# A change to a kernel

A Trainium2 kernel in raw Bass. Each change is traced through the code before it is run; then its result is given, and at the end why.

## The inputs

From the reference program:

~~~python
D_MODEL = 1024
BATCH = 1
SEQ = 512
DEPTH = 2
N_MEM = 256
EPS = 1e-6
HEAD_DIM = 128
RET_HEADS = D_MODEL // (2 * HEAD_DIM)
RET_DK = HEAD_DIM
RET_DV = HEAD_DIM
RET_CHUNK = 128
ROPE_BASE = 10000.0
HG_HEADS = D_MODEL // (2 * HEAD_DIM)
HG_DK = HEAD_DIM
HG_DV = HEAD_DIM
HG_CHUNK = 64
F_FLOOR = 1e-6
DSA_HEADS = D_MODEL // HEAD_DIM
DSA_HD = HEAD_DIM
DSA_BRANCHES = ((128, 1), (512, 4), (2048, 16))
DSA_BLOCK = 128
REL_BUCKETS = 32
REL_MAX_DIST = 2048
XA_HEADS = 4
XA_HD = D_MODEL // XA_HEADS
D_FF = ((8 * D_MODEL // 3 + 127) // 128) * 128
CONV_W = 3
N_EVEN = (DEPTH + 1) // 2
N_ODD = DEPTH // 2
EV_SIZES = (RET_HEADS * RET_DK, RET_HEADS * RET_DK, RET_HEADS * RET_DV, RET_HEADS * RET_DV,
            HG_HEADS * HG_DK, HG_HEADS * HG_DK, HG_HEADS * HG_DV, HG_HEADS * HG_DV)
EV_IN = sum(EV_SIZES)
EV_OUT = RET_HEADS * RET_DV + HG_HEADS * HG_DV
OD_IN = 3 * DSA_HEADS * DSA_HD
OD_OUT = DSA_HEADS * DSA_HD
HEAD_DIM_2 = 64
D_ATTN = D_MODEL // 2
def setup_inputs(seed=0):
    out = dict(first_inputs(seed))
    for name, value in second_inputs(seed + 1).items():
        if name != "x":
            out[name + "_2"] = value
    return out
def setup_inputs(seed=0):
    import zlib
    import numpy as np
    out = dict(_drawn_inputs(seed))
    spreads = {}
    factors = {'ev_ret_norm_g': 3.48,
     'ev_hg_norm_g': 3.3,
     'od_q_norm_g': 8.0,
     'od_k_norm_g': 8.0,
     'xa_norm_g': 8.0,
     'xa_mem_norm_g': 6.813,
     'xa_q_norm_g': 8.0,
     'xa_k_norm_g': 8.0,
     'ffn_conv_b': 4.454,
     'q_norm_g_2': 21.444,
     'k_norm_g_2': 8.0,
     'norm_ffn_g_2': 3.242,
     'pool_scale_2': 3.101}
    for name, (base, spread) in spreads.items():
        noise = np.random.default_rng([zlib.crc32(name.encode()), seed]).standard_normal(out[name].shape)
        drawn = base * np.exp(spread * noise) if base else spread * noise
        out[name] = jnp.asarray(drawn.astype(out[name].dtype))
    for name, factor in factors.items():
        out[name] = (out[name] * factor).astype(out[name].dtype)
    return out
~~~

## The kernel

This version passes the check below. Parts that the changes do not touch are left out, as marked.

~~~python
import contextlib
import math
import numpy as np
import concourse.bass as bass
from concourse import mybir
F32 = mybir.dt.float32
F32R = mybir.dt.float32r
I32 = mybir.dt.int32
ALU = mybir.AluOpType
ACT = mybir.ActivationFunctionType
AX = mybir.AxisListType
P = 128
S = 512
M = 256
D = 1024
KT = D // P
ST = S // P
FT = 22
# ... lines 19 to 21 left out
UNIT = 2048
# ... lines 23 to 32 left out
for _name, _n in (("mix", KT), ("q", 1), ("k", 1), ("cw", 6), ("ps", KT), ("ffn", KT)):
    P2[_name] = (sum(n for _, n in P2.values()), _n)
P2_N = sum(n for _, n in P2.values())
UNITS_1 = (70, 66)
# ... lines 37 to 43 stand in the diff
    return order[:first + 7] + order[first + 8:first + 12] + order[first + 7:first + 8] + order[first + 12:]
LOADS_1 = _behind(_behind(ORDER_1 + tuple(range(len(ORDER_1), sum(UNITS_1))), 20), UNITS_1[0] + 16)
ORDER_2 = (0, 2, 4, 1, 3, 9, 5, 6, 7, 8, 11, 12, 13, 14, 10, 15)
# ... lines 47 to 53 left out
CHAIN_2, CHAIN_P = 128, 0
# ... lines 55 to 91 left out
class Pos:
    def __init__(self):
        self.base, self.off = 0, 0
    @property
    def v(self):
        return self.base + self.off
    @property
    def p(self):
        return self.off % 2
# ... lines 101 to 103 left out
class Counts:
    def __init__(self, eng, chain_sem=None):
        self.eng, self.sem = eng, chain_sem
        self.job = Pos()
        self.unit = Pos()
        self.piece = Pos()
        self.ar = Pos()
        self.sq = Pos()
        self.stat = Pos()
        self.bc = Pos()
        self.nrm = Pos()
        self.rw = Pos()
        self.sm = Pos()
        self.row = Pos()
        self.lay = Pos()
        self.hd = Pos()
        self.mg = Pos()
# ... lines 121 to 130 stand in the diff
        self.eng.wait_ge(self.sem, self.chain.v)
    @contextlib.contextmanager
    def repeat(self, n, **per):
        before = {k: (pos.base, pos.off) for k, pos in self.all.items()}
        with self.eng.Fori(0, n) as i:
            for k, pos in self.all.items():
                if per.get(k, 0):
                    pos.base = pos.base + i * per[k]
            yield i
        for k, (base, off) in before.items():
            pos = self.all[k]
            grew = pos.off - off
            assert grew in (0, per.get(k, 0)), (k, grew, per.get(k, 0))
            pos.base, pos.off = base, off + n * grew
    def layers(self, n, **per):
        before = {k: (pos.base, pos.off) for k, pos in self.all.items()}
        for i in range(n):
            for k, pos in self.all.items():
                pos.base, pos.off = before[k][0] + i * per.get(k, 0), before[k][1]
            yield i
            for k, (base, off) in before.items():
                grew = self.all[k].off - off
                assert i == n - 1 or grew in (0, per.get(k, 0)), (k, grew, per.get(k, 0))
def program(nc, a, out, scratch):
    ctx = contextlib.ExitStack()
    with ctx:
        WS_T = 44
        base = (nc.sbuf_base + 31) // 32 * 32
        ws = ctx.enter_context(nc.sbuf_tensor("ws", [P, WS_T, S], F32))
        assert nc.sbuf_base - base == WS_T * S * 4
        wsr = nc.alloc_sbuf_tensor_at("wsr", [P, WS_T, S], F32R, offset=base)
        def sb(name, shape, dt=F32):
            return ctx.enter_context(nc.sbuf_tensor(name, shape, dt))
        def sem(name):
            return ctx.enter_context(nc.semaphore(name))
        x = sb("x", [P, KT, S])
        hH = sb("hH", [P, KT, S], F32R)
# ... lines 168 to 174 stand in the diff
        ident = sb("ident", [P, P])
        ones = sb("ones", [P, P])
        causal = sb("causal", [P, P])
        hmask = sb("hmask", [P, 6, P])
        hmask_at = nc.sbuf_base - 6 * P * 4
        rbt = hmask[:, 0:4, :].rearrange("p a b -> p (a b)")
        par1 = sb("par1", [P, 2, P1_N])
        parx = sb("parx", [P, PX_N])
        par2 = sb("par2", [P, 3, P2_N])
# ... lines 184 to 186 left out
        fb = sb("fb", [8, 3])
        fbc = sb("fbc", [8, 1])
        halves = sb("halves", [P, 2])
        neghalf = sb("neghalf", [P, 1])
# ... lines 191 to 198 left out
        tick = sb("tick", [P, 4])
# ... lines 200 to 202 left out
        G = ctx.enter_context(nc.psum_tensor("G", [P, 4, S], F32))
        psS = ctx.enter_context(nc.psum_tensor("psS", [P, 2, S], F32))
        psT = ctx.enter_context(nc.psum_tensor("psT", [P, 2, S], F32))
# ... lines 206 to 224 left out
        at = 0
# ... lines 226 to 232 left out
        mH = [wsr[:, at:at + 4, :].rearrange("p a b -> p (a b)").rearrange("p (k c) -> p k c", c=M) for at in MH]
        mL = [wsr[:, at:at + 4, :].rearrange("p a b -> p (a b)").rearrange("p (k c) -> p k c", c=M) for at in ML]
        xv = flat(MV, 4).rearrange("p (t c) -> p t c", c=D)
        xpt = flat(XPT, 4).rearrange("p (h k q) -> p h k q", h=2, k=2)
        ov = flat(OV, 8).rearrange("p (t c) -> p t c", c=D)
# ... lines 238 to 243 stand in the diff
        bm = ws[0:8, 27:29, :].rearrange("p a b -> p (a b)")[:, 0:E_W]
        bs = ws[0:8, 35:37, :].rearrange("p a b -> p (a b)")[:, 0:E_W]
        raw_in = [sem("raw_in0"), sem("raw_in1")]
        wh_ready, wl_ready = sem("wh_ready"), sem("wl_ready")
        job_done, job_free, piece_done = sem("job_done"), sem("job_free"), sem("piece_done")
# ... lines 249 to 253 left out
        taps_ready, prod_ready = sem("taps_ready"), sem("prod_ready")
# ... lines 255 to 281 left out
        bias_sub, bias_exp, bias_sum, bias_ln, bias_row, bias_out = (
            sem("bias_sub"), sem("bias_exp"), sem("bias_sum"), sem("bias_ln"),
            sem("bias_row"), sem("bias_out"))
# ... lines 285 to 290 stand in the diff
        JOBS_ALL = sum(JOBS_1) + 2 * JOBS_2
        def col1(l, name, i, n=1):
            o = P1[name][0] + i
            return par1[:, l, o:o + n]
        def colx(name, i, n=1):
            o = PX[name][0] + i
            return parx[:, o:o + n]
# ... lines 298 to 304 stand in the diff
        def _(sp):
            half = UNIT // 2
            def load_x(m):
# ... lines 308 to 310 left out
            sp.dma_start(raw[:, 0, 0:half], a["units"][0][:, 0:half]).then_inc(half_in, 16)
            load_x(1)
            sp.dma_start(raw[:, 0, half:UNIT], a["units"][0][:, half:UNIT]).then_inc(raw_in[0], 16)
            load_x(2)
            load_x(3)
            sp.dma_start(raw[:, 1, :], a["units"][1]).then_inc(raw_in[1], 16)
            for dst, s_ in ((parx[:], a["parx"]), (par2[:], a["par2"]), (fb[:], a["fb"]),
                            (causal[:], a["causal"]), (hmask[:], a["hg_masks"])):
                sp.dma_start(dst, s_).then_inc(par_in, 16)
            for n in range(2, sum(UNITS_1)):
                sp.wait_ge(wl_ready, n - 1)
                sp.dma_start(raw[:, n % 2, :], a["units"][LOADS_1[n]]).then_inc(raw_in[n % 2], 16)
            for l in range(2):
                first = l * UNITS_2 + sum(UNITS_1)
# ... lines 325 to 348 left out
        def _(pe):
# ... lines 350 to 373 left out
            def plain(op, w=S, operand=None):
                take_unit()
                take_job()
                end_job(two_tiles(op, range(KT), w=w, operand=operand))
                c.unit.off += 1
# ... lines 379 to 388 left out
            def normed(k):
                pe.wait_ge(nl_ready, c.nrm.v + k + 1)
# ... lines 391 to 458 left out
            def residual(op, pieces=None, mem=False, operand=None, begun=None, final=False):
                for jj in range(4):
# ... lines 461 to 467 left out
                    else:
                        take_job()
                        for n, kts in enumerate(pieces):
                            take_unit()
                            mm = two_tiles(op, kts, first=n == 0, last=n == len(pieces) - 1,
                                           operand=operand if jj == 0 else None)
# ... lines 474 to 481 left out
            def first_jobs(spread_out=True, halves_in=False, keys=False):
                def first(k):
                    if halves_in and k == 4:
                        take_unit()
                    pe.wait_ge(rl_ready, c.rw.v + k + 1)
                    if k == KT - 1:
                        total()
                def second(k):
                    if k == 2 and spread_out:
                        spread()
                    elif k == 4 and keys:
                        stats("half", 0, npairs=1)
                if halves_in:
                    pe.wait_ge(w0_ready, 1)
                    take_job()
                    end_job(two_tiles(h_op, range(KT), operand=first))
                    c.unit.off += 1
                else:
                    plain(h_op, operand=first)
                c.rw.off += 8
                plain(h_op, operand=second)
            def attention(rows, nk, probs, score, pv, per_job, scores_read, l, keys_read, fill):
# ... lines 504 to 506 left out
                for s_ in range(rows + PV_LAG):
# ... lines 508 to 517 left out
                    if r >= ST - 1:
                        h, part = (r + 1) // ST - 1, (r + 1) % ST
# ... lines 520 to 547 left out
            h_op, a_op = (hH, hL), (aH, aL)
# ... lines 549 to 551 left out
            cv_op = (wsr[:, CC:CC + 2, :], wsr[:, CB:CB + 2, :])
            xo_op = (wsr[:, XOH:XOH + KT, :], wsr[:, XOL:XOL + KT, :])
            mg_op = (wsr[:, MGH:MGH + KT, :], wsr[:, MGL:MGL + KT, :])
            at_op = (wsr[:, FQ:FQ + 4, :], wsr[:, FK:FK + 4, :])
            def stored(jobs):
                def operand(k):
# ... lines 558 to 563 stand in the diff
                    plain(h_op)
                    plain(h_op)
                def hidden(k):
                    if k % 2 == 0:
                        pe.wait_ge(ffn_ready, c.hd.v + (k // 2 + 2))
                residual(a_op, operand=hidden, pieces=(range(0, 8), range(8, 16), range(16, 22)), final=final)
                c.hd.off += FT // 2
# ... lines 571 to 573 left out
            def bias_rows(part):
                if part == 0:
                    pe.wait_ge(b33_in, 32)
                    pe.wait_ge(b33_mask, 1)
                    pe.wait_ge(ms_ready, c.stat.v)
# ... lines 579 to 586 left out
            for l in range(2):
# ... lines 588 to 740 left out
                else:
# ... lines 742 to 801 left out
                    def pv(h, kt, q0, q1):
                        return pe.matmul(G[:, 1 + 2 * (h % 2), q0 * P:q1 * P], ov[:, kt, h * P:h * P + P],
                                         opt[:, h % 2, kt, q0 * P:q1 * P], start=(kt == 0), stop=(kt == q1 - 1),
                                         skip_group_check=True)
# ... lines 806 to 874 left out
                def pv(h, t, kt, q0, q1):
# ... lines 876 to 895 left out
            for l in c.layers(2, **LAYER):
# ... lines 897 to 978 left out
                before = c.job.v
# ... lines 980 to 1022 left out
                for jj, bank in enumerate((None, psS, psT, None)):
                    if bank is None:
                        take_job()
                    for t in range(2):
                        o = 2 * jj + t
                        dst = G[:, c.job.p * 2 + t, :] if bank is None else bank[:, t, :]
# ... lines 1029 to 1036 left out
                pe.wait_ge(cvl_ready, c.lay.v - 3)
# ... lines 1038 to 1051 left out
                def merged(k):
                    if k % 2 == 0:
                        pe.wait_ge(mgl_ready, c.mh.v + (k // 2 + 1))
# ... lines 1055 to 1061 stand in the diff
            activation = nc.scalar.activation
            def split(done=job_done, count=None):
                g = c.unit
                act.wait_ge(raw_in[g.p], (g.base + (g.off - g.p)) * 8 + 16)
                if count is not None:
                    act.wait_ge(done, count)
                activation(wH[:, g.p, :], raw[:, g.p, :], ACT.Copy).then_inc(wh_ready, 1)
                g.off += 1
            def step(read=None, unit=True):
                act.wait_ge(job_done, c.job.v + 1)
                g = G[:, c.job.p * 2:c.job.p * 2 + 2, :]
                if read:
                    read(g)
                c.job.off += 1
                if unit:
                    split(job_done, c.job.v)
# ... lines 1078 to 1099 left out
            def residual(pieces=False, mem=None, gain=None, begun=False, final=False):
# ... lines 1101 to 1157 left out
            def ffn(l, gain, final=False):
                def pair_step(i):
# ... lines 1160 to 1168 left out
                    else:
                        act.wait_ge(job_free, c.job.v + 3)
                        activation(sq[:, 0], tn[:], ACT.Silu).then_inc(act_g, 1)
                        c.job.off += 1
                        split(job_done, c.job.v)
                    if l is not None:
                        act.wait_ge(taps_ready, c.hd.v + 1)
                        activation(sq[:, 0], sq[:, 0], ACT.Gelu_apprx_tanh).then_inc(act_g, 1)
                    act.wait_ge(prod_ready, c.hd.v + 1)
                    activation(aH[:, bass.ds(i * 2, 2), :], sq[:, 1], ACT.Copy).then_inc(ffn_h, 1)
                    c.job.off += 1
                    c.hd.off += 1
                    split(job_done, c.job.v)
# ... lines 1182 to 1187 stand in the diff
                act.wait_ge(x_in[m], 16)
                for k in (2 * m, 2 * m + 1):
                    activation(hH[:, k, :], x[:, k, :], ACT.Identity, scale=col1(0, "mix", k)).then_inc(rh_ready, 1)
                    c.rw.off += 1
            act.wait_ge(consts, 5)
            activation(rden[:, 0:1], neghalf[:], ACT.Identity)
# ... lines 1194 to 1196 left out
            activation(wH[:, 0, 0:half], raw[:, 0, 0:half], ACT.Copy).then_inc(w0_round, 1)
# ... lines 1198 to 1200 left out
            act.wait_ge(raw_in[0], 16)
            activation(wH[:, 0, half:UNIT], raw[:, 0, half:UNIT], ACT.Copy).then_inc(wh_ready, 1)
# ... lines 1203 to 1335 left out
            for l in c.layers(2, chain=2, **LAYER):
# ... lines 1337 to 1415 left out
                act.wait_ge(cv_ready, c.lay.v - 3)
                activation(wsr[:, CC:CC + 2, :], ws[:, CX:CX + 2, :], ACT.Copy).then_inc(cvh_ready, 1)
# ... lines 1418 to 1421 left out
                for jj in range(4):
                    step(unit=jj % 2 == 1)
                    act.wait_ge(mg_ready, c.mg.v + (5 + jj))
                    activation(wsr[:, MGH + 2 * jj:MGH + 2 * jj + 2, :], ws[:, MG + 2 * jj:MG + 2 * jj + 2, :], ACT.Copy)\
                        .then_inc(mgh_ready, 1)
# ... lines 1427 to 1433 stand in the diff
            V = nc.vector
            def split():
                g = c.unit
                dve.wait_ge(wh_ready, g.v + 1)
                V.tensor_tensor(wL[:, g.p, :], raw[:, g.p, :], wH[:, g.p, :].bitcast(F32), ALU.subtract)\
                    .then_inc(wl_ready, 1)
                g.off += 1
            def split_part(q):
                g = c.unit
                if q == 0:
                    dve.wait_ge(wh_ready, g.v + 1)
                at = slice(q * 512, q * 512 + 512)
                ins = V.tensor_tensor(wL[:, g.p, at], raw[:, g.p, at], wH[:, g.p, at].bitcast(F32), ALU.subtract)
                if q == 3:
                    ins.then_inc(wl_ready, 1)
                    g.off += 1
            def step(read=None, unit=True, act_too=False):
                dve.wait_ge(job_done, c.job.v + 1)
                if act_too:
                    dve.wait_ge(act_read, c.ar.v + 1)
                    c.ar.off += 1
                g = G[:, c.job.p * 2:c.job.p * 2 + 2, :]
                if read:
                    read(g)
                else:
                    dve.wait_ge(job_free, c.job.v + 2)
                    V.memset(tick[:, 0:1], 0.0).then_inc(job_free, 1)
                c.job.off += 1
                if unit:
                    split()
# ... lines 1464 to 1480 left out
            def rstd(pairs, cols, count):
                c.sq.off += pairs
                dve.wait_ge(sq_used, c.sq.v)
                V.tensor_scalar(ms[:, 0:cols], st[:, 0:cols], 1.0 / count, EPS, ALU.mult, ALU.add).then_inc(ms_ready, 1)
                c.stat.off += 1
                dve.wait_ge(rs_ready, c.stat.v)
            def fold(m):
                a_, b_ = (c.sq.off + m) % 2, (c.sq.off + m + 1) % 2
# ... lines 1489 to 1528 left out
            def spread_rms():
                dve.wait_ge(rb_ready, c.bc.v)
                c.link(V.tensor_copy(rbt, psT[:, (c.bc.off - 1) % 2, :]))
# ... lines 1532 to 1538 left out
            def scaled(dst):
                def read(g):
                    V.tensor_tensor(dst, g, rb_pair, ALU.mult).then_inc(job_free, 1)
                return read
            def columns(first, n=ST):
                wait(dve, rb_ready, c.bc.v - 1)
                V.tensor_copy(wide[:, c.bc.p, 0:n], rsb[:, first:first + n]).then_inc(cols_ready, 1)
                c.bc.off += 1
# ... lines 1547 to 1570 left out
            def residual(pieces=False, mem=None, gain=None, begun=False, final=False):
                for jj in range(4):
# ... lines 1573 to 1578 left out
                    def add(g):
                        V.tensor_tensor(x[:, 2 * jj:2 * jj + 2, :], x[:, 2 * jj:2 * jj + 2, :], g, ALU.add)\
                            .then_inc(job_free, 1)
# ... lines 1582 to 1637 left out
            def ffn(l, gain, before=None, final=False):
                def pair_step(i):
# ... lines 1640 to 1651 left out
                    dve.wait_ge(ffn_ready, c.hd.v + 1)
                    step(scaled(sq[:, 1]), unit=False)
                    dve.wait_ge(act_g, c.hd.v + 1)
                    dve.wait_ge(job_free, c.job.v + 2)
                    V.tensor_tensor(sq[:, 1], sq[:, 1], sq[:, 0], ALU.mult).then_inc(prod_ready, 1)
# ... lines 1657 to 1660 left out
                spread_rms()
                dve.wait_ge(job_free, c.job.v + 2)
                V.memset(tick[:, 0:1], 0.0)
                per_chain = 1 if l is not None else 0
                with c.repeat(FT // 2, job=2, unit=2, hd=1, chain=per_chain) as i:
                    pair_step(i)
# ... lines 1667 to 1677 stand in the diff
            V.memset(halves[0:64, 0:1], 1.0).then_inc(consts, 1)
            V.memset(halves[64:P, 1:2], 1.0).then_inc(consts, 1)
            def bias_rows(part):
                dve.wait_ge(b_done, part + 1)
                if part == 0:
                    V.tensor_copy(bb[:, 0:2, 0:S], psS[0:8]).then_inc(b_read, 1)
                else:
# ... lines 1685 to 1690 left out
                    V.tensor_tensor(bb, bb, bm.unsqueeze(1).to_broadcast([8, 3, E_W]), ALU.subtract).then_inc(bias_sub, 1)
# ... lines 1692 to 1716 left out
            def low(m):
                dve.wait_ge(x_in[m], 16)
                for k in (2 * m, 2 * m + 1):
                    dve.wait_ge(rh_ready, c.rw.v + 1)
                    V.scalar_tensor_tensor(hL[:, k, :], x[:, k, :], col1(0, "mix", k), hH[:, k, :].bitcast(F32),
                                           ALU.mult, ALU.subtract).then_inc(rl_ready, 1)
                    c.rw.off += 1
# ... lines 1724 to 1748 left out
            for l in range(2):
                if l == 0:
# ... lines 1751 to 1843 left out
                    def head_norm(src, gain, gate, to=None):
                        rstd(2, 16, P)
                        first = c.bc.off
# ... lines 1847 to 1859 left out
                    first = c.bc.off
# ... lines 1861 to 1932 left out
                else:
                    rstd(4, ST, D)
                    by_token(1)
                    for j in range(9):
# ... lines 1937 to 1939 left out
                        elif j < 8:
                            if j == 4:
                                rstd_raw(4, 1, P)
                                rstd_raw_scaled(rsb, 1)
                                first = c.bc.off
# ... lines 1945 to 2046 left out
                def query_norm(j):
                    dve.wait_ge(sq_used, c.sq.v + j + 1)
                    at = st if j < 2 else G[:, pv_slot * 2 + j - 2, :]
# ... lines 2050 to 2094 left out
            for l in c.layers(2, chain=CHAIN_2, **LAYER):
# ... lines 2096 to 2299 left out
                def branch(unit):
                    for jj in range(4):
                        def gated(g):
# ... lines 2303 to 2308 left out
                            ins = V.tensor_tensor(o, o, sq[:, c.mg.p], ALU.add)
                            ins.then_inc(mg_ready, 1)
                            c.mg.off += 1
                        step(gated, unit=unit(jj))
                branch(lambda jj: jj == 3)
                gates()
# ... lines 2315 to 2322 stand in the diff
            W = nc.gpsimd
            W.memset(ident[:], 0.0).then_inc(pool_chain, 1)
            c.chain.off += 1
            W.memset(ones[:], 1.0).then_inc(consts, 1)
            W.memset(neghalf[:], -0.5).then_inc(consts, 1)
# ... lines 2328 to 2331 left out
            def rstd(dst, cols, at=0):
                pool.wait_ge(ms_ready, c.stat.v + 1)
                W.tensor_tensor(dst[:, at:at + cols], ms[:, at:at + cols], neghalf[:].to_broadcast([P, cols]), ALU.pow)\
                    .then_inc(rs_ready, 1)
                c.stat.off += 1
            def tails(oH, oL, w=S, src=None):
                for k in range(len(oH)):
                    pool.wait_ge(nh_ready, c.nrm.v + 1)
                    W.tensor_tensor(oL[k], src(k) if src else tn[:, k % 2, 0:w], oH[k].bitcast(F32), ALU.subtract).then_inc(nl_ready, 1)
# ... lines 2341 to 2344 left out
            def norm(hs=h_h, ls=h_l, w=S):
                rstd(rsb, w // P)
                tails(hs, ls, w)
            def ffn():
                with c.repeat(FT // 2, hd=1) as i:
                    pool.wait_ge(ffn_h, c.hd.v + 1)
# ... lines 2351 to 2356 stand in the diff
                for i, half in enumerate((8, 16, 32, 64, 128)):
                    if i:
                        pool.wait_ge(tb_ready, i)
                    pair = sums[half // 2].rearrange("p h (n two) -> p h n two", two=2)
                    W.tensor_tensor(sums[half], pair[:, :, :, 0], pair[:, :, :, 1], ALU.mult).then_inc(tb_ready, 1)
            rstd(rsb, ST)
            for l in range(2):
# ... lines 2364 to 2379 left out
                for j in range(4):
                    rstd(rsq, ST, ST * j)
                rstd(rsb, ST)
                ffn()
                if l == 0:
                    rstd(rsb, ST)
# ... lines 2386 to 2392 stand in the diff
                rstd(rsb, 16)
                rstd(rsq[:, 16:32], 16)
                c.lay.off += 1
                c.job.off += 22 + 2 + 4 + 4
                c.job.off += 2 + 4 + 4
                for jj in range(4):
                    pool.wait_ge(mgh_ready, c.mh.v + 1)
                    W.tensor_tensor(wsr[:, MGL + 2 * jj:MGL + 2 * jj + 2, :], ws[:, MG + 2 * jj:MG + 2 * jj + 2, :],
                                    wsr[:, MGH + 2 * jj:MGH + 2 * jj + 2, :].bitcast(F32), ALU.subtract).then_inc(mgl_ready, 1)
# ... lines 2402 to 2409 stand in the diff
    part = w[k0 * P:k1 * P, c0:c1].reshape(k1 - k0, P, c1 - c0).transpose(1, 0, 2).reshape(P, -1)
    u = np.zeros((P, UNIT), np.float32)
    u[:, :part.shape[1]] = part
# ... lines 2413 to 2420 left out
def kernel(**inputs):
# ... lines 2422 to 2434 left out
        both = np.zeros((P, UNIT), np.float32)
# ... lines 2436 to 2453 left out
    par2 = np.stack([np.concatenate(
# ... lines 2455 to 2457 left out
    par2 = np.concatenate([par2, np.zeros((P, 1, P2_N), np.float32)], 1)
    fb = np.concatenate([i["forget_b_2"].T, np.zeros((8, 1), np.float32)], 1)
# ... lines 2460 to 2470 left out
~~~

## The check

Each version is built for the chip and then run in the instruction-level simulator with its race detector on. The run must end, and the outputs must be finite and agree with the reference within bounds. A version can fail by a data race, a semaphore race, a deadlock, NaN or inf, wrong values, a read of memory that it has not written, or a refusal by the build. The simulator fills memory that was never written with NaN and refuses most reads of bytes that still belong to an earlier tile.

## Change 1, to the kernel above

~~~diff
--- before.py
+++ after.py
@@ -37,7 +37,20 @@
 UNITS_2 = 64
 N_UNITS = sum(UNITS_1) + 2 * UNITS_2
 JOBS_1 = (68, 66)
-JOBS_2 = 72
+JOBS_2 = 54
+PAIRS = FT // 2
+FIRST_7 = 2
+MID_7 = PAIRS - FIRST_7 - 2
+PRODUCTS = (("g", 1), ("g", 2), ("u", 1), ("g", 5), ("g", 6), ("u", 2), ("u", 5), ("g", 7), ("u", 6), ("g", 4), ("u", 7),
+            ("g", 3), ("u", 3), ("u", 4))
+SLOTS = (0, 1, 2, 3, 4, 5, 6, 0, 1, 2, 3, 7, 4, 5)
+MADE = (0, 1, 2, 3, 4, 5, 7, 11, 6, 9, 8, 10, 12, 13)
+NP = len(PRODUCTS)
+def behind(idx):
+    return MADE.index(idx) + 1
+def freed(idx):
+    held = [n for n in range(idx) if SLOTS[n] == SLOTS[idx]]
+    return held[-1] + 1 if held else max(n for n in range(NP) if SLOTS[n] == SLOTS[idx]) + 1 - NP
 FILL_V1, FILL_V2, FILL_V3, FILL_O = (0, 1), (2, 3, 5, 7), (9, 11, 13, 15), (18, 22, 26, 30, 34, 36)
 ORDER_1 = (0, 1, 2, 3, 4, 5, 10, 11, 8, 9, 6, 7, 12, 13, 14, 15)
 def _behind(order, first):
@@ -121,10 +134,14 @@
         self.mh = Pos()
         self.pv = Pos()
         self.chain = Pos()
+        self.p7, self.s7, self.e7, self.k7 = Pos(), Pos(), Pos(), Pos()
+        self.p7.base, self.e7.base, self.k7.base = NP, 7, 7
+        self.xt = Pos()
         self.all = {"job": self.job, "unit": self.unit, "piece": self.piece, "ar": self.ar, "sq": self.sq,
                     "stat": self.stat, "bc": self.bc, "nrm": self.nrm, "rw": self.rw, "sm": self.sm,
                     "row": self.row, "lay": self.lay,
-                    "hd": self.hd, "mg": self.mg, "mh": self.mh, "pv": self.pv, "chain": self.chain}
+                    "hd": self.hd, "mg": self.mg, "mh": self.mh, "pv": self.pv, "chain": self.chain,
+                    "p7": self.p7, "s7": self.s7, "e7": self.e7, "k7": self.k7, "xt": self.xt}
     def link(self, ins):
         ins.then_inc(self.sem, 1)
         self.chain.off += 1
@@ -168,7 +185,10 @@
         hL = sb("hL", [P, KT, S], F32R)
         raw = sb("raw", [P, 2, UNIT])
         wH = sb("wH", [P, 2, UNIT], F32R)
+        wl_at = (nc.sbuf_base + 31) // 32 * 32
         wL = sb("wL", [P, 2, UNIT], F32R)
+        assert nc.sbuf_base - wl_at == 2 * UNIT * 4
+        wl_raw = nc.alloc_sbuf_tensor_at("wl_raw", [P, 2, UNIT], F32, offset=wl_at)
         sq = sb("sq", [P, 2, 2, S])
         tn = sb("tn", [P, 2, S])
         wide = sb("wide", [P, 2, S])
@@ -238,6 +258,35 @@
         opt = flat(OPT, 8).rearrange("p (h k q) -> p h k q", h=2, k=4)
         fpt = flat(FPT, 8).rearrange("p (h k q) -> p h k q", h=2, k=4)
         aH, aL = wsr[:, 0:FT, :], wsr[:, FT:2 * FT, :]
+        hidden_raw = ws[:, FT:2 * FT, :]
+        def tiles4(t, k):
+            return t[:, k:k + 2, :].rearrange("p a (b c) -> p (a b) c", c=256)
+        xn = ws[:, 28:36, :]
+        xb = {(i, s): xn[:, 4 * i:4 * i + 4, 256 * s:256 * s + 256] for i in range(2) for s in range(2)}
+        sums_t = {n: tiles4(ws, 36 + 2 * (n - 1)) for n in (1, 2, 3, 4)}
+        X_SRC = {"11": xb[0, 0], "21": xb[1, 0], "22": xb[1, 1], "t1": sums_t[1], "t2": sums_t[2], "t3": sums_t[3],
+                 "t4": sums_t[4]}
+        X_OF = {1: "11", 2: "21", 3: "22", 4: "t4", 5: "t1", 6: "t2", 7: "t3"}
+        XH, XL = {}, {}
+        for n, name in enumerate(("11", "21", "t1")):
+            XH[name], XL[name] = tiles4(wsr, 10 + 4 * n), tiles4(wsr, 12 + 4 * n)
+        for n, name in enumerate(("t2", "t3", "t4", "22")):
+            XH[name], XL[name] = tiles4(hH, 2 * n), tiles4(hL, 2 * n)
+        def piece(w, idx):
+            s_ = SLOTS[idx]
+            return w[:, s_ // 4, s_ % 4 * 512:s_ % 4 * 512 + 512].rearrange("p (k c) -> p k c", c=P)
+        def part(p, t, i):
+            return raw[:, p, :].rearrange("p (k t c) -> p k t c", t=2, c=P)[:, 4 * i:4 * i + 4, t, :]
+        def operand7(idx):
+            p = "gu".index(PRODUCTS[idx][0])
+            n = PRODUCTS[idx][1]
+            if n == 5:
+                return piece(wl_raw, idx)
+            return part(p, *{1: (0, 0), 2: (0, 1), 3: (0, 1), 4: (1, 1), 6: (0, 0), 7: (1, 0)}[n])
+        REGION = {("g", 1): G[:, 0, 0:256], ("g", 5): G[:, 1, 0:256], ("g", 2): G[:, 1, 256:512],
+                  ("u", 1): G[:, 2, 0:256], ("u", 5): G[:, 3, 0:256], ("u", 2): G[:, 3, 256:512]}
+        INTO = {1: 1, 6: 1, 7: 1, 4: 1, 2: 2, 5: 5, 3: 5}
+        left, right = slice(0, 256), slice(256, 512)
         rb33 = ws[0:33, 31, 0:8]
         oh33 = ws[0:33, 19:23, :].rearrange("p a b -> p (a b)")[:, 0:3 * E_W].rearrange("p (b w) -> p b w", b=3)
         bb = ws[0:8, 23:27, :].rearrange("p a b -> p (a b)")[:, 0:3 * E_W].rearrange("p (b w) -> p b w", b=3)
@@ -285,6 +334,9 @@
         lb_sub, lb_exp = sem("lb_sub"), sem("lb_exp")
         act_y, act_g, ffn_h, ffn_ready = sem("act_y"), sem("act_g"), sem("ffn_h"), sem("ffn_ready")
         pooled_done = sem("pooled_done")
+        prod7, round7, low7, sum7 = sem("prod7"), sem("round7"), sem("low7"), sem("sum7")
+        add7, save7 = sem("add7"), sem("save7")
+        xn_ready, xt_ready, xh_ready, xl_ready = sem("xn_ready"), sem("xt_ready"), sem("xh_ready"), sem("xl_ready")
         pd_ready, pdh_ready, pdl_ready = sem("pd_ready"), sem("pdh_ready"), sem("pdl_ready")
         cv_ready, cvh_ready, cvl_ready = sem("cv_ready"), sem("cvh_ready"), sem("cvl_ready")
         mg_ready, mgh_ready, mgl_ready = sem("mg_ready"), sem("mgh_ready"), sem("mgl_ready")
@@ -298,7 +350,8 @@
         def col2(name, i, n=1):
             o = P2[name][0] + i
             return pc[:, o:o + n]
-        LAYER = dict(job=JOBS_2, unit=UNITS_2, sq=12, stat=6, bc=6, row=32, rw=16, sm=2, hd=FT // 2, piece=8,
+        SEVEN = PAIRS - FIRST_7
+        LAYER = dict(p7=SEVEN * NP, s7=SEVEN * 8, e7=SEVEN * 7, k7=SEVEN * 7, xt=1, job=JOBS_2, unit=UNITS_2, sq=12, stat=6, bc=6, row=32, rw=16, sm=2, hd=FT // 2, piece=8,
                      lay=1, ar=14, mg=8, mh=4, pv=4)
         block = ctx.enter_context(nc.Block())
         @block.sync
@@ -558,6 +611,53 @@
                     if k % 2 == 0:
                         pe.wait_ge(job_free, jobs - 1 + k // 2)
                 return operand
+            def seven(first=False):
+                needs = {2: 0, 4: 1, 8: 2, 9: 3, 12: 4}
+                for idx, (of, n) in enumerate(PRODUCTS):
+                    if first and idx in (0, 2):
+                        pe.wait_ge(job_free, c.job.v + (1 if idx == 0 else 2))
+                    if first and idx in (0, 1, 3, 4, 7, 9, 11):
+                        pe.wait_ge(xl_ready, c.xt.v * 7 + {0: 1, 1: 2, 3: 3, 4: 4, 7: 5, 9: 6, 11: 7}[idx])
+                    if idx == 0:
+                        pe.wait_ge(save7, c.k7.v)
+                    elif idx == 2:
+                        pe.wait_ge(add7, c.e7.v)
+                    elif idx == 7:
+                        pe.wait_ge(save7, c.k7.v + 3)
+                    elif idx == 10:
+                        pe.wait_ge(save7, c.k7.v + 6)
+                    elif idx in (4, 8, 9, 12):
+                        pe.wait_ge(add7, c.e7.v + needs[idx])
+                    pe.wait_ge(low7, c.p7.v - NP + behind(idx))
+                    o = REGION[of, INTO[n]]
+                    high, low = XH[X_OF[n]], XL[X_OF[n]]
+                    for k in range(4):
+                        for m, (w, h) in enumerate(((wH, high), (wH, low), (wL, high))):
+                            mm = pe.matmul(o, piece(w, idx)[:, k, :], h[:, k, :],
+                                           start=(n in (1, 2, 5) and k == 0 and m == 0), stop=(k == 3 and m == 2),
+                                           skip_group_check=True)
+                    mm.then_inc(prod7, 1)
+                c.p7.off += NP
+                c.e7.off += 7
+                c.k7.off += 7
+                c.unit.off += 2
+            def ffn7(final=False):
+                first_jobs()
+                for n in range(2 * FIRST_7 - 2):
+                    plain(h_op)
+                seven(first=True)
+                with c.repeat(MID_7, p7=NP, e7=7, k7=7, unit=2):
+                    seven()
+                seven()
+                c.xt.off += 1
+                def hidden(k):
+                    if k == 0:
+                        pe.wait_ge(save7, c.k7.v)
+                        pe.wait_ge(add7, c.e7.v)
+                    if k % 2 == 0:
+                        pe.wait_ge(ffn_ready, c.hd.v + (k // 2 + 2))
+                residual(a_op, operand=hidden, pieces=(range(0, 8), range(8, 16), range(16, 22)), final=final)
+                c.hd.off += FT // 2
             def ffn(final=False):
                 first_jobs()
                 with c.repeat(FT // 2 - 1, job=2, unit=2):
@@ -1055,7 +1155,7 @@
                 residual(mg_op, operand=merged)
                 c.mh.off += 4
                 c.mg.off += 8
-                ffn(l == 1)
+                ffn7(l == 1)
         @block.scalar
         def _(act):
             c = Counts(act, act_chain)
@@ -1182,6 +1282,106 @@
                 with c.repeat(FT // 2, job=2, unit=2, hd=1) as i:
                     pair_step(i)
                 act.wait_ge(ffn_ready, c.hd.v + 1)
+                residual(pieces=True, gain=gain, final=final)
+            def ffn7(gain, final=False):
+                sums_of = {3: 1, 4: 3, 7: 2, 11: 4, 6: 5, 8: 7, 10: 6, 12: 8}
+                def round_(idx, ahead=0):
+                    at = ahead
+                    if idx in (0, 2):
+                        p = idx // 2
+                        act.wait_ge(raw_in[p], (c.unit.base + (c.unit.off + 2 * at)) * 8 + 16)
+                    if idx in sums_of:
+                        act.wait_ge(sum7, c.s7.v + (8 * at + sums_of[idx]))
+                    act.wait_ge(prod7, c.p7.v + (NP * at + freed(idx)))
+                    ins = activation(piece(wH, idx), operand7(idx), ACT.Copy)
+                    ins.then_inc(round7, 1)
+                    if idx in (9, 13):
+                        act.wait_ge(round7, c.p7.v + (NP * at - NP + behind(idx)))
+                        activation(tick[:, 1:2], neghalf[:], ACT.Copy).then_inc(wh_ready, 1)
+                def save(m):
+                    of, n = PRODUCTS[m]
+                    act.wait_ge(prod7, c.p7.v + (m + 1))
+                    if m == 1:
+                        act.wait_ge(add7, c.e7.v)
+                    elif m == 5:
+                        act.wait_ge(add7, c.e7.v + 1)
+                    to = tn if of == "g" else sq[:, 1]
+                    t, at = {2: (0, left), 5: (1, right), 6: (0, right)}[n]
+                    activation(to[:, t, at], REGION[of, INTO[n]], ACT.Copy).then_inc(save7, 1)
+                def hidden_high(i):
+                    act.wait_ge(prod_ready, c.hd.v + (i + 1))
+                    if 2 * i + 1 >= 10:
+                        act.wait_ge(prod7, c.p7.v + 7)
+                    activation(aH[:, 2 * i:2 * i + 2, :], hidden_raw[:, 2 * i:2 * i + 2, :], ACT.Copy).then_inc(ffn_h, 1)
+                def x_high(names):
+                    for name in names:
+                        if name[0] == "t":
+                            act.wait_ge(xt_ready, c.xt.v * 4 + int(name[1]))
+                        activation(XH[name], X_SRC[name], ACT.Copy).then_inc(xh_ready, 1)
+                def seven(i, last=False):
+                    for m in range(NP):
+                        if m in (1, 3, 4, 5, 6, 8):
+                            save(m)
+                        for idx in {0: (5, 7), 1: (11,), 2: (6, 9), 3: (8,), 4: (10,), 5: (12, 13)}.get(m, ()):
+                            round_(idx)
+                        if not last:
+                            for idx in {9: (0, 1), 12: (2, 3), 13: (4,)}.get(m, ()):
+                                round_(idx, 1)
+                        elif m in (6, 7, 9):
+                            hidden_high({6: 0, 7: 1, 9: 2}[m])
+                        elif m == 10:
+                            c.unit.off += 2
+                            split(prod7, c.p7.v + 11)
+                            hidden_high(3)
+                        elif m == 13:
+                            split(prod7, c.p7.v + NP)
+                            c.unit.off -= 4
+                        if m == 9:
+                            act.wait_ge(add7, c.e7.v + 3)
+                            act.wait_ge(prod7, c.p7.v + 10)
+                            activation(sq[:, 0, 1, right], tn[:, 1, right], ACT.Silu)
+                            activation(sq[:, 0, 1, left], REGION["g", 1], ACT.Silu).then_inc(save7, 1)
+                        elif m == 12:
+                            act.wait_ge(add7, c.e7.v + 5)
+                            activation(sq[:, 0, 0, :], tn[:, 0, :], ACT.Silu).then_inc(act_g, 1)
+                    c.unit.off += 2
+                    c.p7.off += NP
+                    c.e7.off += 7
+                    c.k7.off += 7
+                    c.s7.off += 8
+                for i in range(FIRST_7):
+                    if i == FIRST_7 - 1:
+                        act.wait_ge(xn_ready, c.xt.v + 1)
+                        x_high(("11", "21"))
+                    act.wait_ge(job_free, c.job.v + 3)
+                    activation(sq[:, 0], tn[:], ACT.Silu).then_inc(act_g, 1)
+                    c.job.off += 1
+                    if i < FIRST_7 - 1:
+                        split(job_done, c.job.v)
+                        c.job.off += 1
+                        split(job_done, c.job.v)
+                    else:
+                        c.job.off += 1
+                act.wait_ge(job_done, c.job.v - 1)
+                for idx in (0, 1, 2):
+                    round_(idx)
+                x_high(("t1",))
+                round_(3)
+                act.wait_ge(job_done, c.job.v)
+                x_high(("t2",))
+                round_(4)
+                x_high(("t3", "t4", "22"))
+                seven(FIRST_7)
+                with c.repeat(MID_7, p7=NP, e7=7, k7=7, s7=8, unit=2):
+                    seven(FIRST_7)
+                seven(FIRST_7, last=True)
+                c.unit.off += 2
+                c.p7.off -= NP
+                for i in range(4, PAIRS):
+                    hidden_high(i)
+                c.p7.off += NP
+                c.xt.off += 1
+                c.hd.off += PAIRS
                 residual(pieces=True, gain=gain, final=final)
             half = UNIT // 2
             def chunk(m):
@@ -1427,7 +1627,7 @@
                 c.mg.off += 8
                 c.mh.off += 4
                 residual(gain=lambda k: col2("ffn", k))
-                ffn(None, lambda k: col2("mix", k), l == 1)
+                ffn7(lambda k: col2("mix", k), l == 1)
         @block.vector
         def _(dve):
             c = Counts(dve, dve_chain)
@@ -1667,11 +1867,136 @@
                 if before:
                     before()
                 residual(pieces=True, gain=gain, final=final)
+            def ffn7(normed, gain, before=None, final=False):
+                def low(idx, ahead=0):
+                    dve.wait_ge(round7, c.p7.v + (NP * ahead - NP + behind(idx)))
+                    if idx in (3, 6):
+                        dve.wait_ge(sum7, c.s7.v + (8 * ahead + (3 if idx == 3 else 7)))
+                    V.tensor_tensor(piece(wL, idx), operand7(idx), piece(wH, idx).bitcast(F32), ALU.subtract)\
+                        .then_inc(low7, 1)
+                    if idx in (9, 13):
+                        dve.wait_ge(low7, c.p7.v + (NP * ahead - NP + behind(idx)))
+                        V.memset(tick[:, 0:1], 0.0).then_inc(wl_ready, 1)
+                def x_low(n, name):
+                    dve.wait_ge(xh_ready, c.xt.v * 7 + n)
+                    if name[0] == "t":
+                        dve.wait_ge(xt_ready, c.xt.v * 4 + int(name[1]))
+                    V.tensor_tensor(XL[name], X_SRC[name], XH[name].bitcast(F32), ALU.subtract).then_inc(xl_ready, 1)
+                def hidden_low(i):
+                    dve.wait_ge(ffn_h, c.hd.v + (i + 1))
+                    o = aL[:, 2 * i:2 * i + 2, :]
+                    V.tensor_tensor(o, o.bitcast(F32), aH[:, 2 * i:2 * i + 2, :].bitcast(F32), ALU.subtract)\
+                        .then_inc(ffn_ready, 1)
+                def add(m):
+                    of = "u" if m in (5, 10, 12) else "g"
+                    to = sq[:, 1] if of == "u" else tn
+                    n, r, t, at, saved = {1: (1, 1, 0, left, 1), 5: (5, 1, 0, left, 4), 7: (7, 1, 1, right, 2),
+                                          10: (10, 1, 1, right, 5), 11: (11, 5, 0, right, 3), 12: (12, 5, 0, right, 6)}[m]
+                    dve.wait_ge(prod7, c.p7.v + (n + 1))
+                    dve.wait_ge(save7, c.k7.v + saved)
+                    V.tensor_tensor(to[:, t, at], to[:, t, at], REGION[of, r], ALU.add).then_inc(add7, 1)
+                def product(dst):
+                    dve.wait_ge(act_g, c.hd.v + 1)
+                    dve.wait_ge(add7, c.e7.v + 6)
+                    V.tensor_tensor(dst[:, 0, :], sq[:, 1, 0, :], sq[:, 0, 0, :], ALU.mult)
+                    V.tensor_tensor(dst[:, 1, right], sq[:, 1, 1, right], sq[:, 0, 1, right], ALU.mult)
+                    dve.wait_ge(prod7, c.p7.v + NP)
+                    V.tensor_tensor(dst[:, 1, left], REGION["u", 1], sq[:, 0, 1, left], ALU.mult).then_inc(add7, 1)
+                    dve.wait_ge(add7, c.e7.v + 7)
+                    V.memset(tick[:, 0:1], 0.0).then_inc(prod_ready, 1)
+                def seven(dst, first=False, last=False):
+                    for m in range(NP):
+                        if m in (2, 6):
+                            add(m - 1)
+                        elif m in (7, 10, 11, 12):
+                            add(m)
+                        if first and m == 0:
+                            plain_product(FIRST_7 - 1)
+                        for idx in {0: (5,), 1: (7,), 2: (11,), 3: (6, 9), 4: (8,), 5: (10,), 6: (12, 13)}.get(m, ()):
+                            low(idx)
+                        if first and m in (1, 3, 5):
+                            x_low(*{1: (5, "t3"), 3: (6, "t4"), 5: (7, "22")}[m])
+                        if not last and m == 10:
+                            low(0, 1)
+                            low(1, 1)
+                        if not last and m == 13:
+                            low(2, 1)
+                        if last and m in (7, 8, 9):
+                            hidden_low_at({7: 0, 8: 1, 9: 2}[m])
+                        if last and m == 11:
+                            c.unit.off += 2
+                            split()
+                            c.unit.off -= 3
+                    product(dst)
+                    if not last:
+                        low(3, 1)
+                        low(4, 1)
+                    c.unit.off += 2
+                    c.p7.off += NP
+                    c.e7.off += 7
+                    c.k7.off += 7
+                    c.s7.off += 8
+                    c.hd.off += 1
+                def plain_product(i):
+                    dve.wait_ge(job_free, c.job.v + 2)
+                    dve.wait_ge(act_g, c.hd.v)
+                    V.tensor_tensor(hidden_raw[:, 2 * i:2 * i + 2, :], sq[:, 1], sq[:, 0], ALU.mult).then_inc(prod_ready, 1)
+                rstd(4, ST, D)
+                columns(0)
+                spread_rms()
+                dve.wait_ge(job_free, c.job.v + 2)
+                V.memset(tick[:, 0:1], 0.0)
+                hd0 = c.hd.off
+                def hidden_low_at(i):
+                    was = c.hd.off
+                    c.hd.off = hd0
+                    hidden_low(i)
+                    c.hd.off = was
+                for i in range(FIRST_7 - 1):
+                    step(scaled(tn[:]), unit=False)
+                    split()
+                    step(scaled(sq[:, 1]), unit=False)
+                    c.hd.off += 1
+                    plain_product(i)
+                    split()
+                for k in range(KT):
+                    ins = V.scalar_tensor_tensor(xn[:, k, :], x[:, k, :], normed(k), rbt, ALU.mult, ALU.mult)
+                ins.then_inc(xn_ready, 1)
+                dve.wait_ge(xn_ready, c.xt.v + 1)
+                x_low(1, "11")
+                x_low(2, "21")
+                step(scaled(tn[:]), unit=False)
+                for idx in (0, 1, 2):
+                    low(idx)
+                x_low(3, "t1")
+                c.hd.off += 1
+                dve.wait_ge(prod_ready, c.hd.v - 1)
+                step(scaled(sq[:, 1]), unit=False)
+                low(3)
+                x_low(4, "t2")
+                low(4)
+                i = FIRST_7
+                seven(hidden_raw[:, 2 * i:2 * i + 2, :], first=True)
+                with c.repeat(MID_7, p7=NP, e7=7, k7=7, s7=8, unit=2, hd=1) as i:
+                    seven(hidden_raw[:, bass.ds(i * 2 + (2 * FIRST_7 + 2), 2), :])
+                i = PAIRS - 1
+                seven(hidden_raw[:, 2 * i:2 * i + 2, :], last=True)
+                c.unit.off += 1
+                split()
+                for i in range(3, PAIRS):
+                    hidden_low_at(i)
+                c.xt.off += 1
+                if before:
+                    before()
+                residual(pieces=True, gain=gain, final=final)
             def second_gains(params, forget):
                 c.link(V.tensor_copy(pc[:], params.rearrange("p a b -> p (a b)")))
                 V.tensor_copy(fbc[:], forget)
                 V.tensor_scalar(gqk[:, 5:6], col2("q", 0), col2("k", 0), 64 ** -0.5, ALU.mult, ALU.mult)
             dve.sem_inc(job_free, 2)
+            dve.sem_inc(prod7, NP)
+            dve.sem_inc(add7, 7)
+            dve.sem_inc(save7, 7)
             dve.sem_inc(ffn_ready, 1)
             V.memset(rb33[32:33, :], MASKED).then_inc(b33_mask, 1)
             c.link(V.memset(halves[:], 0.0))
@@ -2315,8 +2640,8 @@
                 branch(lambda jj: jj % 2 == 1)
                 c.mh.off += 4
                 residual(gain=lambda k: col2("ffn", k))
-                ffn(None, lambda k: col2("mix", k),
-                    (lambda: second_gains(par2[:, 1:2, :], fb[:, 1:2])) if l == 0 else None, l == 1)
+                ffn7(lambda k: col2("ffn", k), lambda k: col2("mix", k),
+                     (lambda: second_gains(par2[:, 1:2, :], fb[:, 1:2])) if l == 0 else None, l == 1)
         @block.gpsimd
         def _(pool):
             c = Counts(pool, pool_chain)
@@ -2351,6 +2676,43 @@
                     W.tensor_tensor(aL[:, bass.ds(i * 2, 2), :], sq[:, 1], aH[:, bass.ds(i * 2, 2), :].bitcast(F32),
                                     ALU.subtract).then_inc(ffn_ready, 1)
                     c.hd.off += 1
+            def ffn7():
+                def minus(dst, a_, b_, op=ALU.subtract):
+                    c.s7.off += 1
+                    W.tensor_tensor(dst, a_, b_, op).then_inc(sum7, 1)
+                def sums_of(p, s1):
+                    a11, a12, a21, a22 = part(p, 0, 0), part(p, 0, 1), part(p, 1, 0), part(p, 1, 1)
+                    first, second = (1, 2) if p == 0 else (behind(2), behind(5))
+                    if p == 0:
+                        pool.wait_ge(prod7, c.p7.v - NP + 11)
+                    else:
+                        pool.wait_ge(prod7, c.p7.v + 1)
+                    pool.wait_ge(round7, c.p7.v - NP + first)
+                    minus(s1, a21, a22, ALU.add)
+                    pool.wait_ge(sum7, c.s7.v)
+                    minus(a21, a11, a21)
+                    pool.wait_ge(low7, c.p7.v - NP + first)
+                    minus(a11, s1, a11)
+                    pool.wait_ge(low7, c.p7.v - NP + second)
+                    pool.wait_ge(sum7, c.s7.v)
+                    minus(a12, a12, a11)
+                def seven():
+                    sums_of(0, piece(wl_raw, 3))
+                    sums_of(1, piece(wl_raw, 6))
+                    c.p7.off += NP
+                pool.wait_ge(xn_ready, c.xt.v + 1)
+                W.tensor_tensor(sums_t[1], xb[0, 1], xb[0, 0], ALU.subtract).then_inc(xt_ready, 1)
+                pool.wait_ge(xt_ready, c.xt.v * 4 + 1)
+                W.tensor_tensor(sums_t[2], xb[1, 1], sums_t[1], ALU.subtract).then_inc(xt_ready, 1)
+                W.tensor_tensor(sums_t[3], xb[1, 1], xb[0, 1], ALU.subtract).then_inc(xt_ready, 1)
+                pool.wait_ge(xt_ready, c.xt.v * 4 + 2)
+                W.tensor_tensor(sums_t[4], xb[1, 0], sums_t[2], ALU.subtract).then_inc(xt_ready, 1)
+                c.xt.off += 1
+                seven()
+                with c.repeat(MID_7, p7=NP, s7=8):
+                    seven()
+                seven()
+                c.hd.off += PAIRS
             def level_sums():
                 pool.wait_ge(tn_ready, c.nrm.v + 4)
                 pool.wait_ge(t4_ready, 1)
@@ -2386,7 +2748,7 @@
             c.job.off = sum(JOBS_1)
             c.lay.off = 3
             c.sq.off, c.bc.off, c.row.off, c.piece.off = 0, 0, 0, 0
-            for l in c.layers(2, chain=CHAIN_P, job=JOBS_2, stat=6, hd=FT // 2, lay=1, mg=8, mh=4):
+            for l in c.layers(2, chain=CHAIN_P, p7=SEVEN * NP, s7=SEVEN * 8, xt=1, job=JOBS_2, stat=6, hd=FT // 2, lay=1, mg=8, mh=4):
                 rstd(rsb, ST)
                 rstd(rsb, 16)
                 rstd(rsq, 16)
@@ -2402,8 +2764,8 @@
                     c.mh.off += 1
                 c.mg.off += 8
                 rstd(rsb, ST)
-                ffn()
-                c.job.off += 4 + 22 + 4
+                ffn7()
+                c.job.off += 4 + 2 * FIRST_7 + 4
 def _columns(v):
     return np.asarray(v, np.float32).reshape(-1, P).T
 def _unit(w, k0, k1, c0, c1):
~~~

### Trace

1. Inventory, in diff order.
- Constants: `JOBS_2` becomes 54; there are 14 `PRODUCTS`, with `SLOTS`, `MADE`, `behind` and `freed`.
- `Counts` gains p7 (base 14), s7, e7 and k7 (base 7), and xt.
- `wl_raw` aliases `wL` as F32.
- New views: `hidden_raw` (ws rows 22-43), `xn` (28-35), `sums_t` (36-43), `XH`/`XL` (wsr 10-21, hH, hL), and `REGION` over G banks 0-3.
- New semaphores: prod7, round7, low7, sum7, add7, save7 and the x ones.
- `LAYER` grows.
- PE, ACT, DVE and Pool each get an `ffn7`. DVE pre-increments prod7 by 14, add7 by 7 and save7 by 7.

2. Counts. 72 - 22 + 4 = 54 jobs. Pool adds 22+2+4+4, 2+4+4 and 4+4+4, which is 54. Pairs: 2 plain, then 1 + 7 + 1 trips of `seven`, which is 11. Units: 4 + 18 = 22, as before. `SEVEN` = 9, so p7 grows 126, s7 72, and e7 and k7 63, matching `LAYER`.

3. Algebra. Weights give S1 = a21+a22, `a21` becomes a11-a21, `a11` becomes S1-a11, and `a12` becomes a12-S2. Inputs give t1 = B12-B11, t2 = B22-t1, t3 = B22-B12, t4 = B21-t2. The last sign is flipped, so accumulating product 4 into region 1 subtracts the usual term. Region 1 runs P1, +P6, +P7, +P4. C11 = P2 + P1, C22 = P5 + U3, C12 = U2 + (P5+P3), and C21 is read from region 1. All four quadrants come out right, including through `X_OF`.

4. Could Pool destroy weights early? `minus(a11, s1, a11)` waits on low7 for product 0 or 2, and `minus(a12, ...)` on low7 for 1 or 5; each low follows its round. In-place `low(3)` waits sum7 +3, and `low(6)` waits +7, after S1's last Pool read. S1 for g goes to slot 3, whose last user is index 10: `c.p7.v - NP + 11`. On the first trip round7 >= 1 implies ACT passed `job_done, c.job.v - 1`, so plain half 0 is free. Slot 6 waits for product 0, which follows the last plain job on the in-order PE.

5. Raw reload. `wl_ready` is raised at indices 9 and 13. In `MADE`, index 9 has position 10, and the g products 0, 1, 3, 4, 7 and 11 precede it, so raw[:,0] is finished. Index 13 is last for u. Round 0 of the next trip, issued by ACT at m=9, needs a DMA released by DVE at m=3; round 2 at m=12 needs the release at m=6. No cycle arises.

6. Slot reuse. freed(7) = 1, freed(12) = 5, freed(0) = 8-14, freed(4) = 13-14. An ahead round of 0 therefore waits prod7 of the current trip +8, when index 7 has left slot 0. In the last trip, the split after +11 covers slots 0-3, and the one after 14 covers half 1. ACT's unit moves +2, two splits, -4, +2, +2, for a net +4; DVE's is +2, split, -3, +2, +1, split, also +4.

7. Hidden and x buffers. Pair 3 first overlaps xn (row 28), and is written one trip after the last `x_low`. `hidden_high(5)` overwrites XH rows 10-11 and waits for products 0-6 of the last trip, which include every user of "11", "21" and "t1". hH is reused only after `job_done, c.job.v`. The first `seven` waits xl_ready 1 to 7 in the order in which DVE makes them. These close.

8. Staging reads. Saves in order are g2, g5, g6, u2, u5, u6, then the Silu; adds are 1, 5, 7, 10, 11, 12, then the product. Index 4 waits add 1, index 7 save 3, index 8 add 2, index 9 add 3, index 10 save 6, index 12 add 4. Every accumulation into a region follows the read of its earlier value. By bytes, the regions are safe.

9. PSUM is guarded by bank as well. `("g", 5): G[:, 1, 0:256]` and `("g", 2): G[:, 1, 256:512]` share one 2 KiB bank, as do u5 and u2 in bank 3. The Trainium skill's page on PSUM says that two engines on one bank and quadrant at once collide even on disjoint columns, and that the hardware does not arbitrate. What separates PE's index 6 (u5, bank 3 left) from ACT's `save(5)` (u2, bank 3 right)?

10. On the first `seven`, p7 = 14. ACT's `save(5)` waits prod7 >= 19 plus 1, that is 20, and add7 >= 8, then reads bank 3 on all partitions. PE raises prod7 to 20 as index 5 ends and proceeds to index 6. Index 6 appears in none of the elif arms (0, 2, 7, 10 and 4, 8, 9, 12) and in no xl_ready arm. Its only wait is low7 >= 14 - 14 + behind(6) = 9, raised by DVE at m=3 after product 3's round work; nothing there depends on save 4. PE therefore writes bank 3 for twelve 256-column matmuls while ACT may read that bank.

11. Could low7 order it indirectly? low(6) follows ACT's round 6, issued at ACT m=2, before ACT reaches m=5. So `low7` = 9 can precede `save(5)` and cannot imply it. The first wait that covers save 4 is index 10's save7 +6, after index 6 has finished. The middle and last trips have the same waits.

12. Other pairs of the same kind. Index 3 (g5, bank 1) against `save(1)` (g2, bank 1) is separated only by index 2's duration; PE has no save7 +1 wait. The next trip's index 1 (g2) against DVE's `add(11)` on bank 1 left: index 0 waits save7 of the trip, index 1 waits `low(1, 1)`, and both can be met before `add(11)`, which DVE issues after that low.

13. Clearing bits. A start at index 6 clears bank 3 bits, but u2 is complete and never accumulated again. u3 adds onto u5, whose bits remain set until the next u2. Values are unaffected by the flags.

14. Weighing. Counts, slots, weight sums, staging and deadlock order all close. What does not close is bank sharing: index 6 against `save(5)` is expected at nearly the same moment in every trip, with the two looser pairs behind it. The bytes are disjoint, so a check that looks only at bytes would let the version through; a check by bank would report it in the first `seven`. The forecast is a PSUM bank conflict, with real room for a pass.

Verdict before the run: it fails with a data race (chance of passing: 45 in 100).

### Result

The version failed with a data race.

~~~text
PsumBankConflict: PSUM bank conflict (core 0): PE WRITE(G) and the earlier Activation READ(G) both use PSUM bank 1, partitions 0-31, and nothing orders them: the earlier instruction is Activation instruction #738 and engine PE is only synchronized with Activation instructions through #730.
Prior Instruction I-15402 : ACT Activation wait:S[add7]>=7 out=[dt.float32@tn_set:[[1024, 128], [1, 256]]] in=[dt.float32@G_set+768:[[2048, 128], [1, 256]], 0, 1, 0] func=ActivationFunctionType.Copy  update:S[save7]++1
Current Instruction I-9357 :  PE Matmult wait:S[low7]>=4 out=[dt.float32@G_set+512:[[2048, 128], [1, 256]]] in=[dt.float32r@wsr_49_set+9216:[[22528, 128], [1, 256]], dt.float32r@wH_set+1536:[[4096, 128], [1, 128]]] start_tensor_calc=True stop_tensor_calc=False tile_size=(128, 128) tile_position=(0, 0) 
~~~

## Trying a fix

Step 12 found this pair. `low7` >= 4 is PE's index 3, writing bank 1 at offset 512; `Activation` #738 is `save(1)`, reading offset 768, and PE reaches only #730. Step 10's index 6 and step 12's index 1 lack waits too, so all three need their reader's count.

~~~diff
--- before.py
+++ after.py
@@ -621,4 +621,10 @@
                     if idx == 0:
                         pe.wait_ge(save7, c.k7.v)
+                    elif idx == 1:
+                        pe.wait_ge(add7, c.e7.v - 2)
+                    elif idx == 3:
+                        pe.wait_ge(save7, c.k7.v + 1)
+                    elif idx == 6:
+                        pe.wait_ge(save7, c.k7.v + 4)
                     elif idx == 2:
                         pe.wait_ge(add7, c.e7.v)
~~~

Index 1 now follows the previous trip's fifth add, index 3 follows `save(1)`, and index 6 follows `save(5)`. None of these readers needs the product that waits for it: `save(1)` needs products 0 and 1, and `save(5)` needs products 0 to 5 and the first add. No count changes. The other bank pairs already close through existing waits. The remaining risk is a fault outside `REGION`, in left-out buffer users or in semaphore order, that this stop hid. Chance of passing: 77 in 100.

The patched version read memory that it had not written, or went out of bounds.

~~~text
RuntimeError: Attempt to read data for sbuf tensor wsr_49 (id: 7) accessed memory that's potentially conflicting with
  - ws (line 176, 
~~~

### A second try, on top of the first

The bank conflict is no longer reported; the first patch went past it, and a fault that it hid now shows. The message is cut after "line 176, ": a read through `wsr_49` meets bytes that belong to `ws`. `product` and `plain_product` write each pair through `hidden_raw`, which is `ws` rows 22 to 43. `hidden_low` then reads the same rows as `o.bitcast(F32)`, where `o` is a slice of `aL`, the `wsr` view of them. Nothing writes those rows through `wsr` between the two, so the read goes through the wrong owner. `hidden_high` already reads `hidden_raw`, and `low(3)` reads `wl_raw` while writing `wL`. The repair has to read the rows through `hidden_raw` and keep `aL` as destination only. The printed `operand7`, `X_SRC` and `sums_of` reads already use the view that wrote them.

~~~diff
--- before.py
+++ after.py
@@ -1892,5 +1892,5 @@
                     dve.wait_ge(ffn_h, c.hd.v + (i + 1))
                     o = aL[:, 2 * i:2 * i + 2, :]
-                    V.tensor_tensor(o, o.bitcast(F32), aH[:, 2 * i:2 * i + 2, :].bitcast(F32), ALU.subtract)\
+                    V.tensor_tensor(o, hidden_raw[:, 2 * i:2 * i + 2, :], aH[:, 2 * i:2 * i + 2, :].bitcast(F32), ALU.subtract)\
                         .then_inc(ffn_ready, 1)
                 def add(m):
~~~

The source is now read through the view that wrote it, and each row pair passes to `wsr` in that same instruction, as slot 3 passes from `wl_raw` to `wL` in `low(3)`. Bytes, engine, waits and counts stay as they were: `ffn_h` still puts the high part's read before the overwrite. The risk left is the tail of the last trip, the closing residual and the second layer, which the run may not have reached. Chance of passing: 80 in 100.

The patched version passed the check.

The run confirms the waits and the `hidden_raw` read together, not on a chip. The waits cure the bank conflict with just the counts needed. The view edit moves no byte: the instruction reads the same addresses, and only the owner seen by the simulator changes. Given up is any overlap of index 1 with `add(11)`, index 3 with `save(1)` and index 6 with `save(5)`.

## Why change 1 failed

Two accesses to PSUM from different engines have to be ordered whenever they share a bank and a quadrant, even on disjoint columns. The rule is in the Trainium skill's PSUM page. The old jobs were kept apart by `job_free` counts that their readers raise; that PE waited for them before each write is inferred, since the body of `take_job` is left out. The new products wait on `job_free` only at indices 0 and 2 of the first trip, which covers the plain jobs before them and none of the new reads.

A second rule governs aliased views: the simulator refuses most reads of bytes that still belong to another tensor. The old `ffn` had no such read, since Pool took `sq[:, 1]` as its source and only wrote `aL`.

A chip would be harmed by the first fault whenever the accesses overlap: the page reports PSUM_COLLISION (status 1004) and wrong data read, on disjoint columns too. The kernel was not run on a chip.

The trace in hindsight. The forecast was right. Step 9 decided it by applying the rule per bank, and step 12 named the reported pair.

Step 11 is false in "The first wait that covers save 4 is index 10's save7 +6": index 8 waits add7 +2, which `add(5)` raises only after `save7` +4. Index 6 still precedes it.

Step 14 is also false in "a check that looks only at bytes would let the version through": with the bank pairs ordered, the run still stopped at a read of bytes that belonged to `ws`.

Step 14 ranks wrongly in calling the others "two looser pairs behind it": the reported pair is one of them, and index 3 is issued before index 6. The check goes by synchronization, so index 2's duration orders nothing.

The result settles the doubt whether the check is by bytes or by bank. Step 7 followed the hidden rows only by overlap and time, and no step asked through which view `hidden_low` reads them.

To carry over. When a change packs two matmul accumulators into one PSUM bank and quadrant, check that waits order every two accesses to it from different engines, above all each PE write against the ACT or DVE reads of the other half, even where the columns are disjoint. Where two tensors alias the same bytes, the simulator also asks of most reads that they go through the tensor that last wrote them.
